# A change to a kernel

A Trainium2 kernel in raw Bass. Each change is traced through the code before it is run; then its result is given, and at the end why.

## The inputs

From the reference program:

~~~python
D_MODEL = 1024
BATCH = 1
SEQ = 512
DEPTH = 1
DEC_BATCH = 1
DEC_SEQ = 64
PAST_LEN = 512
CHUNK = 64
N_META = 16
RET_HEADS = 4
RET_DK = 64
RET_DV = 128
SWA_HEADS = 8
SWA_KV_HEADS = 2
SWA_HD = 64
WINDOW = 128
ROPE_THETA = 10000.0
N_GROUPS = 4
EXPERTS_PER_GROUP = 8
N_EXPERTS = N_GROUPS * EXPERTS_PER_GROUP
TOP_K_IN_GROUP = 2
EXPERT_FF = 256
EPS = 1e-6
NEG_INF = -1e30
RET_Q = RET_HEADS * RET_DK
RET_V = RET_HEADS * RET_DV
SWA_Q = SWA_HEADS * SWA_HD
SWA_KV = SWA_KV_HEADS * SWA_HD
MIX_WIDTH = RET_V + SWA_Q
IN_WIDTH = 2 * RET_Q + 2 * RET_V + SWA_Q + 2 * SWA_KV
SPLIT_POINTS = (RET_Q, 2 * RET_Q, 2 * RET_Q + RET_V, 2 * RET_Q + 2 * RET_V,
                2 * RET_Q + 2 * RET_V + SWA_Q, 2 * RET_Q + 2 * RET_V + SWA_Q + SWA_KV)
kernel_name = "hymba_retention_swa_hmoe_stream_step"
_drawn_inputs = setup_inputs
def setup_inputs(seed: int = 0) -> dict:
    key = jax.random.key(seed)
    ks = jax.random.split(key, 20)
    def nrm(k, shape, scale):
        return jax.random.normal(k, shape, jnp.float32) * scale
    return {
        "x_prompt": nrm(ks[0], (BATCH, SEQ, D_MODEL), 1.0),
        "x_sample": nrm(ks[1], (DEC_BATCH, DEC_SEQ, D_MODEL), 1.0),
        "cache_ret_state": nrm(ks[2], (DEPTH, DEC_BATCH, RET_HEADS, RET_DK, RET_DV), 0.1),
        "cache_swa_k": nrm(ks[3], (DEPTH, DEC_BATCH, WINDOW, SWA_KV_HEADS, SWA_HD), 1.0),
        "cache_swa_v": nrm(ks[4], (DEPTH, DEC_BATCH, WINDOW, SWA_KV_HEADS, SWA_HD), 1.0),
        "meta_tokens": nrm(ks[5], (N_META, D_MODEL), 1.0),
        "norm1_g": 1.0 + nrm(ks[6], (DEPTH, D_MODEL), 0.01),
        "w_in": nrm(ks[7], (DEPTH, D_MODEL, IN_WIDTH), D_MODEL ** -0.5),
        "q_norm_g": 1.0 + nrm(ks[8], (DEPTH, SWA_HD), 0.01),
        "k_norm_g": 1.0 + nrm(ks[9], (DEPTH, SWA_HD), 0.01),
        "ret_norm_g": 1.0 + nrm(ks[10], (DEPTH, RET_V), 0.01),
        "attn_sinks": nrm(ks[11], (DEPTH, SWA_HEADS), 0.5),
        "w_out": nrm(ks[12], (DEPTH, MIX_WIDTH, D_MODEL), MIX_WIDTH ** -0.5),
        "norm2_g": 1.0 + nrm(ks[13], (DEPTH, D_MODEL), 0.01),
        "w_group": nrm(ks[14], (DEPTH, D_MODEL, N_GROUPS), D_MODEL ** -0.5),
        "w_expert": nrm(ks[15], (DEPTH, D_MODEL, N_EXPERTS), D_MODEL ** -0.5),
        "w_gate": nrm(ks[16], (DEPTH, N_EXPERTS, D_MODEL, EXPERT_FF), D_MODEL ** -0.5),
        "w_up": nrm(ks[17], (DEPTH, N_EXPERTS, D_MODEL, EXPERT_FF), D_MODEL ** -0.5),
        "w_down": nrm(ks[18], (DEPTH, N_EXPERTS, EXPERT_FF, D_MODEL), EXPERT_FF ** -0.5),
    }
def setup_inputs(seed=0):
    import zlib
    import numpy as np
    out = dict(_drawn_inputs(seed))
    spreads = {}
    factors = {'norm1_g': 3.028,
     'q_norm_g': 8.0,
     'k_norm_g': 5.223,
     'ret_norm_g': 2.754,
     'attn_sinks': 8.0,
     'norm2_g': 3.124}
    for name, (base, spread) in spreads.items():
        noise = np.random.default_rng([zlib.crc32(name.encode()), seed]).standard_normal(out[name].shape)
        drawn = base * np.exp(spread * noise) if base else spread * noise
        out[name] = __import__('jax').numpy.asarray(drawn.astype(out[name].dtype))
    for name, factor in factors.items():
        out[name] = (out[name] * factor).astype(out[name].dtype)
    return out
~~~

## The kernel

This version passes the check below. Parts that the changes do not touch are left out, as marked.

~~~python
from contextlib import ExitStack
import numpy as np
import concourse.bass as bass
from concourse import mybir
ALU = mybir.AluOpType
ACT = mybir.ActivationFunctionType
F32 = mybir.dt.float32
F32R = mybir.dt.float32r
I32 = mybir.dt.int32
AX_X = mybir.AxisListType.X
P = 128
D = 1024
KD = D // P
SEQ, DEC, NMETA = 512, 64, 16
T_TOK = SEQ + DEC
T_ALL = T_TOK + NMETA
NT = 5
TAIL = 4
# ... lines 19 to 21 left out
QH, HD = 8, 64
# ... lines 23 to 26 left out
NG, EPG = 4, 8
NE = NG * EPG
NPAIR = NE // 2
FF = 256
CAP = 64
LEVELS = T_TOK // CAP
PER_LEVEL = 17
EPS = 1e-6
NEG = -1e30
OFF = 64.0
C_RQK, C_RV, C_RG, C_SQ, C_SKV = 0, 512, 1024, 1536, 2048
CHUNKS = [(C_SKV, 256), (C_SQ, 512), (C_RQK, 512), (C_RV, 512), (C_RG, 512)]
SKV, SQ, RQK, RV, RG = range(5)
RING = 4
OUT_K = [4, 5, 6, 7, 0, 1, 2, 3]
ORDER = [TAIL, 0, 1, 2, 3]
UNITS = [(t, g, hh) for t in ORDER for g in range(2) for hh in range(2)]
RUNITS = [(t, par) for t in ORDER for par in range(2)]
OUT0 = len(CHUNKS)
def plan():
    slots = KD * (len(CHUNKS) + 2)
    before = [[] for _ in range(slots)]
# ... lines 49 to 61 stand in the diff
    for n in range(len(UNITS)):
        s = u0 + n
        before[s + 1].append(("norm", n))
        before[s + 2].insert(0, ("pT", n))
        after[s + 2].append(("value", n))
        after[s].append(("score", n))
    for i, t in enumerate(ORDER):
        after[KD * RG + i].append(("rT", t))
    for par in range(2):
        after[KD * RG + NT + par].append(("meta_state", par))
    tail = [[] for _ in range(len(RUNITS) + 3)]
    for m, (t, par) in enumerate(RUNITS):
        if m > 1:
            tail[m].append(("rn", m - 2))
        if m:
            tail[m].append(("ro", m - 1))
        tail[m].append(("ra", m))
        if m > 1:
            tail[m].append(("rm", m - 2))
    n = len(RUNITS)
    tail[n] += [("rn", n - 2), ("ro", n - 1), ("rm", n - 2)]
    tail[n + 1] += [("rn", n - 1), ("rm", n - 1)]
    lone = KD * OUT0 + 4
    first = lone - 2
    for s in range(first, lone):
        after[s] += tail[s - first]
    tail[-1].append(("states_out",))
    for t in range(NT):
        s = KD * (OUT0 + 1) + t
        after[s].append(("square", 0, t))
        after[s].append(("hT", 0, t))
        after[s + 1].append(("logit", 0, t))
    order = []
    for s in range(slots):
        if s == lone:
            for x in tail[lone - first:]:
                order += x
        order += before[s] + [("piece", s // KD, s % KD)] + after[s]
    for t in range(NT):
        order += [("evict", OUT0 + 1, t), ("square", 1, t), ("hT", 1, t)]
        if t:
            order.append(("logit", 1, t - 1))
    order.append(("logit", 1, NT - 1))
    free, held, steps = [0, 1, 2], {}, []
    last = {"kT": "kT", "qT": "qT", "rT": "rT", "meta_state": "meta_state", "score": "value", "ra": "rm",
            "hT": "logit"}
    unit = {"score": "u", "norm": "u", "pT": "u", "value": "u", "ra": "r", "ro": "r", "rn": "r", "rm": "r"}
    for x in order:
# ... lines 110 to 113 left out
        steps.append(x + (bank,))
        if kind in last.values() and key in held:
            free.append(held.pop(key))
    return steps
def rows_of(t):
    return P if t < TAIL else DEC + NMETA
def out_rows(t):
    return P if t < TAIL else DEC
def constants():
    p = np.arange(P)
    at, cols = {}, []
    def put(name, a):
# ... lines 126 to 128 left out
        cols.append(a)
# ... lines 130 to 139 left out
    half = HD // 2
# ... lines 141 to 146 left out
    step = np.stack([p, np.where(p < DEC, p, p - DEC)], 0)[..., None] + 1.0
# ... lines 148 to 153 left out
    put("token", np.where(tok < T_TOK, tok, 0))
    put("expert_row0", np.tile(np.arange(NE) * CAP, (P, 1)))
    put("pair_row0", np.tile(np.arange(NE) % 2 * CAP, (P, 1)))
    return np.ascontiguousarray(np.concatenate(cols, 1)), at
def root_steps(eng, step, x, tmp):
    u, y, a = tmp[:, 0], tmp[:, 1], tmp[:, 2]
    step(eng.tensor_scalar(y.bitcast(I32), x.bitcast(I32), -0.5, float(0x5F1FFFF9), ALU.mult, ALU.add))
    step(eng.tensor_tensor(a, y, y, ALU.mult))
    step(eng.tensor_tensor(a, a, x, ALU.mult))
    step(eng.tensor_scalar(a, a, -0.703952253, 0.703952253 * 2.38924456, ALU.mult, ALU.add))
# ... lines 164 to 166 left out
    step(eng.tensor_scalar(a, u, 0.375, -1.25, ALU.mult, ALU.add))
    step(eng.tensor_tensor(a, a, u, ALU.mult))
    step(eng.tensor_scalar(a, a, 1.875, None, ALU.add))
    step(eng.tensor_tensor(y, a, y, ALU.mult))
    return y
def stream_step(nc, consts, x_prompt, x_sample, cache_ret_state, cache_swa_k, cache_swa_v,
# ... lines 173 to 178 left out
    hn_d = nc.dram_tensor("hn_d", [T_TOK, D], F32, kind="Internal").ap()
    y_d = nc.dram_tensor("y_d", [LEVELS * NE * CAP, D], F32, kind="Internal").ap()
# ... lines 181 to 186 left out
    with ExitStack() as ctx:
        def sb(name, shape, dt=F32):
            return ctx.enter_context(nc.sbuf_tensor(name, shape, dt))
# ... lines 190 to 204 left out
        qk_g = sb("qk_g", [P, 2, HD])
        sinks = sb("sinks", [P, QH])
        w_router = sb("w_router", [P, KD, NG + NE])
        small = sb("small", [P, 160])
# ... lines 209 to 217 stand in the diff
        ssq = sb("ssq", [P, 8])
        attn = ExitStack()
        def sba(name, shape, dt=F32):
            return attn.enter_context(nc.sbuf_tensor(name, shape, dt))
        state_p = sba("state_p", [P, 2, RDV])
        state_s = sba("state_s", [P, 2, RDV])
        rope_g = sba("rope_g", [P, 2, 2, NT, HD])
        rqk = sba("rqk", [P, NT, 512])
        rv = sba("rv", [P, NT, 512])
        gate = sba("gate", [P, NT, 512])
        sk = sba("sk", [P, NT, P])
        sv = sba("sv", [P, NT, P])
        rT = sba("rT", [P, 4, T_ALL])
# ... lines 231 to 236 left out
        h_a = sba("h_a", [P, 512])
        h_b = sba("h_b", [P, 512])
        squares = sba("squares", [P, 3, 256])
        h_sq = squares[:, :, :].rearrange("p a n -> p (a n)")[:, 0:512]
# ... lines 241 to 246 left out
        mix_lo = sba("mix_lo", [P, 4, T_ALL], F32R)
        with nc.sbuf_tensor("sq", [P, NT, 4, 2, HD], F32) as sq:
            pass
        mix_hi = sba("mix_hi", [P, NT * 512], F32R)[:, 0:4 * T_ALL].rearrange("p (j n) -> p j n", j=4)
        xT_hi = sba("xT_hi", [P, KD, T_ALL], F32R)
        xT_lo = sba("xT_lo", [P, KD, T_ALL], F32R)
        w_raw = sba("w_raw", [P, RING, 512])
        w_hi = sba("w_hi", [P, RING, 512], F32R)
        w_lo = sba("w_lo", [P, RING, 512], F32R)
# ... lines 256 to 258 left out
        xg = rows
        y_sb = sb("y_sb", [P, 2, D])
        xgT = sb("xgT", [P, 2, KD, P])
        glu = sb("glu", [P, 3, FF])
# ... lines 263 to 271 stand in the diff
        r32 = sb("r32", [P, NT, NG, EPG])
# ... lines 273 to 279 stand in the diff
        row_k = sb("row_k", [P, 2 * NT])
        row_l = sb("row_l", [P, 2 * NT])
        lvl_a = sb("lvl_a", [P, 2 * NT])
        lvl_b = sb("lvl_b", [P, 2 * NT])
# ... lines 284 to 302 left out
        raw_in = [sem(f"raw_in{s}") for s in range(RING)]
        hi_done = sem("hi_done")
        split = sem("split")
        piece_used = sem("piece_used")
# ... lines 307 to 313 left out
        acc_free = sem("acc_free")
# ... lines 315 to 319 left out
        dve_step = sem("dve_step")
        raw_sq = sem("raw_sq")
        raw_sq_used = sem("raw_sq_used")
        posted = sem("posted")
        k_ps = sem("k_ps")
        q_ps = sem("q_ps")
        r_ps = sem("r_ps")
        mix_clear = sem("mix_clear")
# ... lines 328 to 409 left out
        kv_out = sem("kv_out")
        STEPS = plan()
        nth = {}
# ... lines 413 to 421 left out
        def _(sp):
# ... lines 423 to 430 left out
            def load_piece(src, width, i, s, first):
                if not first:
                    sp.wait_ge(split, i - RING + 1)
                sp.dma_start(w_raw[:, s, 0:width], src).then_inc(raw_in[s], 16)
            for c, (col, width) in enumerate(CHUNKS):
                if c == 0:
                    for k in range(KD):
                        load_piece(w_in_v[:, k, col:col + width], width, k, k % RING, k < RING)
                    continue
                with sp.Fori(0, KD // RING) as r:
                    for s in range(RING):
                        k = r * RING + s
                        load_piece(w_in_v[:, bass.ds(k, 1), col:col + width].rearrange("p o n -> p (o n)"),
                                   width, k + KD * c, s, False)
            for n in range(2):
                for j, k in enumerate(OUT_K):
                    load_piece(w_out_v[:, k, n * 512:n * 512 + 512], 512, KD * (len(CHUNKS) + n) + j,
                               j % RING, False)
# ... lines 449 to 452 left out
            sp.wait_ge(kv_out, 16 * 6)
            sp.wait_ge(st_out, 16 * 4)
            def load_pair(p, u, first):
                if not first:
                    sp.wait_ge(gu_ps, p - 1)
                for e in range(2):
                    for m, v in enumerate((gate_v, up_v)):
                        sp.dma_start(w_moe[:, u, e, m, :], v[bass.ds(p * 2 + e, 1)].rearrange("o p n -> p (o n)")
                                     ).then_inc(gu_in[u], 16)
                if not first:
# ... lines 463 to 468 left out
            with sp.Fori(1, NPAIR // 2) as i:
# ... lines 470 to 472 left out
            n_most = sp.value_load(most_i[0:1, 0:1], min_val=0, max_val=T_TOK)
            with sp.If(n_most > CAP):
                sp.wait_ge(y_ps, NPAIR)
                with sp.Fori(1, LEVELS) as lv:
                    with sp.Fori(0, NPAIR) as p:
                        it = (lv - 1) * NPAIR + p
                        sp.wait_ge(L_y, it + 1)
                        for e in range(2):
                            for m, v in enumerate((gate_v, up_v, down_v)):
# ... lines 482 to 494 left out
        def _(pool):
            rt = w_router[:, :, :]
            def alone():
                pool.sem_inc(pool_pass, 1)
            pool.dma_start(g2_both[:, :, :], norm2_g).then_inc(g_in, 16)
            pool.dma_start(retgT[:, :], ret_norm_g).then_inc(g_in, 16)
            pool.dma_start(qk_g[:, 0, :], q_norm_g.to_broadcast([P, HD])).then_inc(g_in, 16)
# ... lines 502 to 521 stand in the diff
                steps[0] += 1
                pool.wait_ge(root_step, steps[0])
            for m, b in [x[1:] for x in STEPS if x[0] == "ro"]:
                R = out_rows(RUNITS[m][0])
                pool.wait_ge(ms_ready, m + 1)
                root_steps(nc.gpsimd, step, ms_r[0:R, b, :], root_r[0:R, b])
# ... lines 528 to 534 stand in the diff
                    alone()
                nc.gpsimd.tensor_copy(idx_now[:, u, :], idx[:, bass.ds(p, 1)]).then_inc(idx_c, 1)
                pool.wait_ge(idx_c, p + 1)
                if not first:
                    alone()
# ... lines 540 to 547 left out
            with pool.Fori(1, NPAIR // 2) as i:
# ... lines 549 to 551 left out
            n_most = pool.value_load(most_i[0:1, 0:1], min_val=0, max_val=T_TOK)
            with pool.If(n_most > CAP):
                pool.wait_ge(xg_ps, NPAIR)
                with pool.Fori(1, LEVELS) as lv:
                    pool.wait_ge(L_idx, lv)
                    alone()
                    with pool.Fori(0, NPAIR) as p:
                        it = (lv - 1) * NPAIR + p
                        pool.wait_ge(L_xt, it + 1)
                        alone()
                        nc.gpsimd.tensor_copy(idx_now[:, 0, :], idx[:, bass.ds(p, 1)]).then_inc(L_col, 1)
                        pool.wait_ge(L_col, it + 1)
                        alone()
# ... lines 565 to 567 left out
            def fetch(levels):
                for t in range(NT):
                    for k in range(2):
                        n = out_rows(t)
                        pool.indirect_dma_start(out=y_tok[0:n, t, k, :], out_offset=None,
                                                in_=y_d[0:levels * NE * CAP, :],
# ... lines 574 to 585 left out
        def _(pe):
# ... lines 587 to 593 left out
            for t in range(NT):
                pe.wait_ge(x_in[t], 16 if t < TAIL else 32)
                R = rows_of(t)
# ... lines 597 to 608 left out
            def piece(c, kk, b):
                n = KD * c + kk
                s = n % RING
                pe.wait_ge(split, n + 1)
                width = CHUNKS[c][1] if c < OUT0 else 512
                if c < OUT0:
                    a_hi, a_lo = xT_hi[:, kk, :], xT_lo[:, kk, :]
                elif kk < 4:
                    a_hi, a_lo = mix_hi[:, kk, :], mix_lo[:, kk, :]
                    if c == OUT0:
                        pe.wait_ge(mix_clear, 1)
                        pe.wait_ge(o_hi, len(UNITS) - 3 + kk)
                        pe.wait_ge(o_lo, len(UNITS) - 3 + kk)
                else:
                    a_hi, a_lo = xT_hi[:, kk - 4, :], xT_lo[:, kk - 4, :]
                    if c == OUT0 and kk == 4:
                        pe.wait_ge(rm_hi, len(RUNITS))
                        pe.wait_ge(rm_lo, len(RUNITS))
                for t in range(NT):
                    R = rows_of(t)
                    if kk == 0 and c > 0:
                        pe.wait_ge(acc_free, nth["evict", c - 1, t])
                    for j, (a, w) in enumerate(((a_hi, w_hi), (a_hi, w_lo), (a_lo, w_hi))):
                        l = mm(acc[0:R, t, 0:width], a[:, P * t:P * t + R], w[:, s, 0:width],
                               start=(kk == 0 and j == 0), stop=(kk == KD - 1 and j == 2))
                    if kk == KD - 1:
                        l.then_inc(acc_done, 1)
                    elif t == NT - 1:
                        l.then_inc(piece_used, 1)
                if kk == KD - 1:
                    pe.wait_ge(acc_done, NT * (c + 1))
                    pe.sem_inc(piece_used, 1)
            def kT(t, b):
                R = rows_of(t)
                take(b)
                pe.wait_ge(posted, nth["post", SKV, t])
# ... lines 645 to 650 left out
            def qT(t, b):
                R = rows_of(t)
                take(b)
                pe.wait_ge(posted, nth["post", SQ, t])
# ... lines 655 to 657 left out
                l.then_inc(q_ps, 1)
                busy[b] = [(qT_ev, nth["qT", t])]
            def rT_(t, b):
                R = rows_of(t)
                take(b)
                pe.wait_ge(posted, nth["post", RQK, t])
# ... lines 664 to 668 left out
            def score(i, b):
                t, g, hh = UNITS[i]
                take(b)
                pe.wait_ge(qT_ev, nth["qT", t])
# ... lines 673 to 729 left out
            def meta_state(par, b):
                take(b)
                pe.wait_ge(acc_free, nth["evict", RV, TAIL])
                pe.wait_ge(posted, nth["post", RQK, TAIL])
                outer(DEC, NMETA, TAIL, par, b)
                busy[b] = [(st_new, st_nth["meta_state", par])]
            def ret_scores(m, b):
# ... lines 737 to 740 left out
                pe.wait_ge(rT_ev, nth["rT", t])
# ... lines 742 to 776 left out
            def hid_T(n, t, b):
                R = out_rows(t)
                take(b)
                pe.wait_ge(acc_free, nth["evict", OUT0 + n, t])
# ... lines 781 to 785 left out
            def logit(n, t, b):
                R = out_rows(t)
                pe.wait_ge(hT_ev, nth["hT", n, t])
# ... lines 789 to 793 left out
            does = {"piece": piece, "kT": kT, "qT": qT, "rT": rT_, "score": score, "pT": probs_T,
# ... lines 795 to 842 left out
            def first_half(p, u, rnd, first):
                if not first:
                    pe.wait_ge(xg_ev, p)
                rows_T(p, u, rnd * 16 + 16).then_inc(xg_ps, 1)
                pe.wait_ge(xg_ev, p + 1)
                pe.wait_ge(gu_in[u], rnd * 64 + 64)
                gate_up(u, u, u).then_inc(gu_ps, 1)
            def second_half(p, u, rnd, first):
# ... lines 851 to 853 left out
                pe.wait_ge(dn_in[u], rnd * 32 + 32)
                if not first:
# ... lines 856 to 858 left out
            pe.wait_ge(acc_free, NT * (OUT0 + 2))
# ... lines 860 to 862 left out
            with pe.Fori(1, NPAIR // 2) as i:
# ... lines 864 to 869 left out
            n_most = pe.value_load(most_i[0:1, 0:1], min_val=0, max_val=T_TOK)
            with pe.If(n_most > CAP):
                pe.wait_ge(y_ev, NPAIR)
                pe.sem_inc(L_xt, 1)
                pe.sem_inc(L_y, 1)
                with pe.Fori(1, LEVELS) as lv:
                    pe.wait_ge(L_oh, lv)
                    find_rows().then_inc(L_ips, 1)
                    with pe.Fori(0, NPAIR) as p:
# ... lines 879 to 890 left out
        def _(act):
            af = nc.scalar.activation
            steps = [0]
            def step(ins):
                ins.then_inc(act_step, 1)
                steps[0] += 1
                act.wait_ge(act_step, steps[0])
            squared = [0]
# ... lines 899 to 906 left out
            for t in range(NT):
                R = rows_of(t)
# ... lines 909 to 913 left out
                step(af(rqk[0:R, 0:2, :].rearrange("p a n -> p (a n)"), x_sb[0:R, t, :], ACT.Square,
                        accum_out=ssq[0:R, t:t + 1]))
                for half in range(2):
                    n += 1
                    act.wait_ge(xt_part, n)
                    nc.scalar.copy(xT_hi[:, 4 * half:4 * half + 4, P * t:P * t + R],
                                   part[:, half, :, 0:R]).then_inc(xt_hi, 1)
            act.wait_ge(rstd_ready, 1)
            def evict(c, t, b):
                if c >= OUT0:
                    return
                R = rows_of(t)
                r1 = rstd1[0:R, t:t + 1]
                act.wait_ge(acc_done, NT * c + t + 1)
                if c == SKV:
                    af(sk[0:R, t, :], acc[0:R, t, 0:P], ACT.Copy, scale=r1)
                    af(sv[0:R, t, :], acc[0:R, t, P:2 * P], ACT.Copy, scale=r1).then_inc(acc_free, 1)
                    return
# ... lines 932 to 952 stand in the diff
                act.dma_start(v_shift[64:128, :, :], sv[0:64, 0:4, :]).then_inc(shift_in, 16)
                act.dma_start(v_shift[0:64, 1:4, :], sv[64:128, 0:3, :]).then_inc(shift_in, 16)
                act.dma_start(own[0:64, :, 0, :], sv[0:64, 0:4, :]).then_inc(shift_in, 16)
                act.dma_start(own[0:64, :, 1, :], sv[64:128, 0:4, :]).then_inc(shift_in, 16)
            def keys_out(b):
                act.wait_ge(posted, NT)
                for out_p, out_s, rows_, old in ((k_prompt, k_sample, sk, ck), (v_prompt, v_sample, sv, cv)):
                    op = out_p.rearrange("o b w g d -> (o b w) (g d)")
                    os = out_s.rearrange("o b w g d -> (o b w) (g d)")
                    act.dma_start(op, rows_[:, 3, :]).then_inc(kv_out, 16)
                    act.dma_start(os[DEC:, :], rows_[0:DEC, TAIL, :]).then_inc(kv_out, 16)
                    act.dma_start(os[0:WINDOW - DEC, :], old[DEC:, :]).then_inc(kv_out, 16)
            def kT(t, b):
                R = rows_of(t)
                act.wait_ge(k_ps, nth["kT", t])
                if t == TAIL:
                    nc.scalar.copy(skT[:, CACHE0:CACHE0 + P], side[:, b, P:2 * P])
                nc.scalar.copy(skT[:, P * t:P * t + R], side[:, b, 0:R]).then_inc(kT_ev, 1)
            def rT_(t, b):
                R = rows_of(t)
                act.wait_ge(r_ps, nth["rT", t])
                nc.scalar.copy(rT[:, :, P * t:P * t + R],
                               side[:, b, :].rearrange("p (j n) -> p j n", j=4)[:, :, 0:R]).then_inc(rT_ev, 1)
            def score(i, b):
                R = out_rows(UNITS[i][0])
                act.wait_ge(s_max, i + 1)
                for hl in range(2):
                    af(probs[0:R, b, hl, :], side[0:R, b, 256 * hl:256 * hl + KEYS], ACT.Exp,
                       scale=HD ** -0.5, bias=soft[0:R, b, 2 + hl:3 + hl], accum_out=soft[0:R, b, 4 + hl:5 + hl])
                af(soft[0:R, b, 8:10], soft[0:R, b, 6:8], ACT.Exp).then_inc(s_exp, 1)
            def probs_T(i, b):
                R = out_rows(UNITS[i][0])
                act.wait_ge(pT_ps, i + 1)
                nc.scalar.copy(probsT[:, b, 0, :, 0:R],
                               side[:, b, 0:2 * P].rearrange("p (j n) -> p j n", j=2)[:, :, 0:R])
                nc.scalar.copy(probsT[0:CH + NMETA, b, 1, :, 0:R],
                               side[0:CH + NMETA, b, 2 * P:].rearrange("p (j n) -> p j n", j=2)[:, :, 0:R]
                               ).then_inc(pT_ev, 1)
            def value(i, b):
# ... lines 992 to 994 left out
                if i == 0:
                    act.wait_ge(mix_clear, 1)
                nc.scalar.copy(mix_hi[:, 2 * g + hh, P * t:P * t + R], side[:, b, 0:R]).then_inc(o_hi, 1)
            def ret_out(m, b):
                R = out_rows(RUNITS[m][0])
                act.wait_ge(ro_ps, m + 1)
                af(squares[0:R, b, :], side[0:R, b, 2 * P:], ACT.Square).then_inc(ro_sq, 1)
            def ret_T(m, b):
# ... lines 1003 to 1005 left out
                nc.scalar.copy(xT_hi[:, par:4:2, P * t:P * t + R], part_r[:, b, :, 0:R]).then_inc(rm_hi, 1)
# ... lines 1007 to 1012 left out
            def square(n, t, b):
                R = out_rows(t)
                act.wait_ge(acc_free, nth["evict", OUT0 + n, t])
                act.wait_ge(ssq_clear, 2)
                if nth["square", n, t] > 1:
# ... lines 1018 to 1024 stand in the diff
                if kind in does:
                    does[kind](*args)
            act.wait_ge(rstd2_rdy, 1)
            for t in range(NT):
# ... lines 1029 to 1032 left out
                af(rows[0:R, b, :], x_sb[0:R, t, :], ACT.Copy, scale=rstd2[0:R, t:t + 1]).then_inc(hn_rows, 1)
# ... lines 1034 to 1036 left out
            step(af(r4b[:, :, :], r4[:, :, :], ACT.Exp))
            act.sem_inc(r_expd, 1)
            act.wait_ge(r_exp, 2)
            af(small[:, 20:25], small[:, 25:30], ACT.Exp).then_inc(r_expd, 1)
            def pair_out(p, u, rnd, first):
                act.wait_ge(y_ps, p + 1)
                if not first:
                    act.wait_ge(y_out[u], rnd * 16)
                step_free(nc.scalar.copy(y_sb[:, u, :], acc[:, 2:4, :].rearrange("p b n -> p (b n)")), p)
# ... lines 1046 to 1050 left out
            def pair_exp(p, u, first):
                act.wait_ge(gu_ps, p + 1)
                if not first:
                    act.wait_ge(e_act, p)
                af(glu[:, 0, :], acc[:, u, 0:FF], ACT.Exp, scale=-1.0).then_inc(e_exp, 1)
# ... lines 1056 to 1061 left out
            with act.Fori(1, NPAIR // 2 - 1) as i:
# ... lines 1063 to 1068 left out
            n_most = act.value_load(most_i[0:1, 0:1], min_val=0, max_val=T_TOK)
            with act.If(n_most > CAP):
                act.wait_ge(y_out[0], 8 * NPAIR)
                act.sem_inc(L_ye, 1)
                act.sem_inc(L_out, 16)
                with act.Fori(1, LEVELS) as lv:
                    with act.Fori(0, NPAIR) as p:
                        it = (lv - 1) * NPAIR + p
                        act.wait_ge(L_gu, it + 1)
                        af(glu[:, 0, :], acc[:, 0, 0:FF], ACT.Exp, scale=-1.0).then_inc(L_ex, 1)
                        act.wait_ge(L_y, it + 2)
                        act.wait_ge(L_out, it * 16 + 16)
                        nc.scalar.copy(y_sb[:, 0, :], acc[:, 2:4, :].rearrange("p b n -> p (b n)")).then_inc(L_ye, 1)
# ... lines 1082 to 1085 left out
        def _(dve):
            tt = nc.vector.tensor_tensor
            ts = nc.vector.tensor_scalar
            stt = nc.vector.scalar_tensor_tensor
            red = nc.vector.tensor_reduce
            steps = [0]
            def step(ins):
                ins.then_inc(dve_step, 1)
                steps[0] += 1
                dve.wait_ge(dve_step, steps[0])
            def inv_root(n, R=P):
# ... lines 1097 to 1102 stand in the diff
            n = 0
            for t in range(NT):
                R = rows_of(t)
                for half in range(2):
# ... lines 1107 to 1120 left out
            step(ts(ms[:, 0:NT], ssq[:, 0:NT], 1.0 / D, EPS, ALU.mult, ALU.add))
            step(nc.vector.tensor_copy(rstd1[:, :], inv_root(NT)))
            dve.sem_inc(rstd_ready, 1)
            dve.wait_ge(g_in, 16 * 6)
            for a in range(2):
                g = qk_g[:, a:a + 1, :].to_broadcast([P, NT, HD])
                step(tt(rope_g[:, a, 0], cos_t, g, ALU.mult))
                h = HD // 2
# ... lines 1129 to 1132 left out
            def rope(src, nh, R, cos, sin):
                h = HD // 2
                s = src.rearrange("p (n d) -> p n d", n=nh)
                a = h_a[0:R, 0:nh * HD].rearrange("p (n d) -> p n d", n=nh)
                b = h_b[0:R, 0:nh * HD].rearrange("p (n d) -> p n d", n=nh)
                step(tt(a, s, cos.unsqueeze(1).to_broadcast([R, nh, HD]), ALU.mult))
                step(tt(b[:, :, 0:h], s[:, :, h:], sin[:, 0:h].unsqueeze(1).to_broadcast([R, nh, h]), ALU.mult))
                step(tt(b[:, :, h:], s[:, :, 0:h], sin[:, h:].unsqueeze(1).to_broadcast([R, nh, h]), ALU.mult))
# ... lines 1141 to 1146 stand in the diff
                if c == RG:
                    squared[0] += 1
                    dve.wait_ge(raw_sq, squared[0])
                    step(ts(h_a[0:R, :], h_sq[0:R, :], 1.0, None, ALU.add))
                    dve.sem_inc(raw_sq_used, 1)
                    step(nc.vector.reciprocal(h_b[0:R, :], h_a[0:R, :]))
                    tt(gate[0:R, t, :], gate[0:R, t, :], h_b[0:R, :], ALU.mult).then_inc(posted, 1)
                    return
                if c == RQK:
                    raw = rqk[0:R, t, :]
                    a = rope(raw, 8, R, cos_t[0:R, t], sin_t[0:R, t])
                    tt(raw.rearrange("p (n d) -> p n d", n=8), a,
                       ret_scale[0:R, t // TAIL, :].unsqueeze(2).to_broadcast([R, 8, HD]), ALU.mult
# ... lines 1160 to 1173 stand in the diff
                    tt(raw.rearrange("p (n d) -> p n d", n=2), a, r, ALU.mult).then_inc(posted, 1)
                    return
                for g in range(2):
                    l = tt(sq[0:R, t, :, g, :], a[:, 4 * g:4 * g + 4, :],
                           factor[:, 4 * g:4 * g + 4].unsqueeze(2).to_broadcast([R, 4, HD]), ALU.mult)
                l.then_inc(posted, 1)
            def meta_v(b):
                dve.wait_ge(acc_free, NT)
# ... lines 1182 to 1184 left out
            def qT(t, b):
                R = rows_of(t)
                dve.wait_ge(q_ps, nth["qT", t])
                nc.vector.tensor_copy(sqT[:, :, P * t:P * t + R],
                                      side[:, b, :].rearrange("p (j n) -> p j n", j=4)[:, :, 0:R]
                                      ).then_inc(qT_ev, 1)
            def score(i, b):
                t, g, hh = UNITS[i]
                R = out_rows(t)
                if i == 0:
                    dve.wait_ge(q_ps, NT)
                    nc.vector.memset(mix_hi[:, :, T_TOK:].bitcast(F32), 0.0)
                    nc.vector.memset(mix_lo[:, :, T_TOK:].bitcast(F32), 0.0).then_inc(mix_clear, 1)
                dve.wait_ge(s_ps, i + 1)
                s2 = side[:, b, :].rearrange("p (h n) -> p h n", h=2)
                if t == 0:
                    nc.vector.memset(s2[0:64, :, 0:WINDOW], NEG)
                    step(nc.vector.memset(s2[64:128, :, 0:CH], NEG))
                sink = sinks[0:R, 4 * g + 2 * hh:4 * g + 2 * hh + 2]
                v = soft[0:R, b, :]
                step(red(v[:, 0:2], s2[0:R, :, 0:KEYS], AX_X, ALU.max))
                step(stt(out=v[:, 0:2], in0=v[:, 0:2], scalar=HD ** -0.5, in1=sink, op0=ALU.mult, op1=ALU.max))
                ts(v[:, 2:4], v[:, 0:2], -1.0, None, ALU.mult)
                tt(v[:, 6:8], sink, v[:, 0:2], ALU.subtract).then_inc(s_max, 1)
            def norm(i, b):
# ... lines 1210 to 1212 left out
                step(tt(v[:, 10:12], v[:, 4:6], v[:, 8:10], ALU.add))
                step(nc.vector.reciprocal(v[:, 12:14], v[:, 10:12]))
                tt(probs[0:R, b], probs[0:R, b], v[:, 12:14].unsqueeze(2).to_broadcast([R, 2, KEYS]), ALU.mult
                   ).then_inc(s_prob, 1)
            def value(i, b):
                t, g, hh = UNITS[i]
                R = out_rows(t)
                dve.wait_ge(o_hi, i + 1)
                tok = slice(P * t, P * t + R)
                tt(mix_lo[:, 2 * g + hh, tok], side[:, b, 0:R], mix_hi[:, 2 * g + hh, tok].bitcast(F32),
                   ALU.subtract).then_inc(o_lo, 1)
            def ps_state(par, b):
                return side[64 * par:64 * par + 64, b, 0:2 * P].rearrange("p (i v) -> p i v", i=2)
            def meta_state(par, b):
# ... lines 1227 to 1236 left out
            def ret_out(m, b):
# ... lines 1238 to 1244 left out
                step(tt(tmp, ps_state(par, b), state[hs], ALU.add))
                tt(state[hs], tmp, decay[hs, t // TAIL, :].unsqueeze(2).to_broadcast([64, 2, RDV]), ALU.mult
                   ).then_inc(st_new, 1)
                step(red(ssq[0:R, 0:2], squares[0:R, b, :].rearrange("p (j n) -> p j n", j=2), AX_X, ALU.add))
                ts(ms_r[0:R, b, :], ssq[0:R, 0:2], 1.0 / RDV, EPS, ALU.mult, ALU.add).then_inc(ms_ready, 1)
            def ret_norm(m, b):
                t, par = RUNITS[m]
                R = out_rows(t)
                dve.wait_ge(posted, nth["post", RG, t])
                a = h_a[0:R, 0:2 * P].rearrange("p (j n) -> p j n", j=2)
                g2 = gate[0:R, t, :].rearrange("p (j q n) -> p j q n", j=2, q=2)[:, :, par, :]
# ... lines 1256 to 1268 left out
            def evict(c, t, b):
                if c < OUT0:
                    return
                R = out_rows(t)
                cols = slice(512 * (c - OUT0), 512 * (c - OUT0) + 512)
                dve.wait_ge(acc_done, NT * c + t + 1)
                tt(x_sb[0:R, t, cols], x_sb[0:R, t, cols], acc[0:R, t, :], ALU.add).then_inc(acc_free, 1)
            def hid_T(n, t, b):
                R = out_rows(t)
                dve.wait_ge(hT_ps, nth["hT", n, t])
# ... lines 1279 to 1281 left out
            def logit(n, t, b):
                R = out_rows(t)
                if n == 0 and t == 0:
                    step(nc.vector.memset(logits[:, :, :], 0.0))
                dve.wait_ge(lg_ps, nth["logit", n, t])
                ps = side[0:R, b, 0:NG + NE]
                if n == 0:
# ... lines 1289 to 1295 stand in the diff
                if kind in does:
                    does[kind](*args)
            dve.wait_ge(sq2, 2 * NT)
            step(tt(ms[:, 0:NT], ssq2[:, 0, :], ssq2[:, 1, :], ALU.add))
            step(ts(ms[:, 0:NT], ms[:, 0:NT], 1.0 / D, EPS, ALU.mult, ALU.add))
            step(nc.vector.tensor_copy(rstd2[:, :], inv_root(NT)))
            dve.sem_inc(rstd2_rdy, 1)
            dve.wait_ge(lg_ev, 2 * NT)
            step(tt(logits[:, :, :], logits[:, :, :], rstd2[:, :].unsqueeze(2).to_broadcast([P, NT, NG + NE]),
# ... lines 1305 to 1309 left out
            def first_of(oh_out, vals, top, n):
                c = cand[:, :, 0:n]
                step(tt(c, vals, wide(top, n), ALU.is_equal))
                step(ts(small[:, 100:100 + n], iota[:, 0:n], -OFF, None, ALU.add))
                step(tt(c, c, small[:, 100:100 + n].unsqueeze(1).to_broadcast([P, NT, n]), ALU.mult))
                step(red(col(120), c, AX_X, ALU.min))
                step(tt(oh_out, c, wide(col(120), n), ALU.is_equal))
            step(red(col(30), gl, AX_X, ALU.max))
            step(tt(r4[:, :, :], gl, wide(col(30), NG), ALU.subtract))
            dve.sem_inc(r_exp, 1)
            first_of(oh_g[:, :, :], gl, col(30), NG)
            e4 = logits[:, :, NG:].rearrange("p t (g e) -> p t g e", g=NG)
            for t in range(NT):
                step(tt(r32[:, t], e4[:, t], oh_g[:, t, :].unsqueeze(2).to_broadcast([P, NG, EPG]), ALU.mult))
            step(red(el[:, :, :], r32[:, :, :, :].rearrange("p t g e -> p t e g"), AX_X, ALU.add))
            step(red(col(35), el[:, :, :], AX_X, ALU.max))
            first_of(oh_e[:, 0], el[:, :, :], col(35), EPG)
            step(stt(out=el2[:, :, :], in0=oh_e[:, 0], scalar=NEG, in1=el[:, :, :], op0=ALU.mult, op1=ALU.add))
            step(red(col(40), el2[:, :, :], AX_X, ALU.max))
            first_of(oh_e[:, 1], el2[:, :, :], col(40), EPG)
            step(tt(col(25), col(40), col(35), ALU.subtract))
            dve.sem_inc(r_exp, 1)
            for k in range(2):
                for g in range(NG):
                    step(tt(oh[:, k, :, EPG * g:EPG * g + EPG], oh_e[:, k],
                            wide(oh_g[:, :, g], EPG), ALU.mult))
            step(tt(chosen[:, :, :], oh[:, 0], oh[:, 1], ALU.add))
            step(nc.vector.memset(chosen[DEC:, TAIL, :], 0.0))
            dve.sem_inc(m_ready, 1)
            dve.wait_ge(r_expd, 2)
            step(red(col(50), r4b[:, :, :], AX_X, ALU.add))
            step(ts(col(55), col(20), 1.0, None, ALU.add))
# ... lines 1342 to 1344 left out
            for k in range(2):
                for t in range(NT):
                    o2 = oh[:, k, t, :].rearrange("p (a b) -> p a b", b=2)
                    j = k * NT + t
                    step(tt(pair_tok[:, j, :], o2[:, :, 0], o2[:, :, 1], ALU.add))
                    step(ts(pair_tok[:, j, :], pair_tok[:, j, :], const("token")[:, t:t + 1], None, ALU.mult))
            dve.wait_ge(rank_ps, 1)
            step(nc.vector.tensor_copy(rank[:, :, :], side3[:, 0:NE * NT].rearrange("p (t e) -> p t e", t=NT)))
            step(red(most[:, :], side3[:, NE * NT:NE * NT + NE], AX_X, ALU.max))
            step(nc.vector.tensor_copy(most_i[:, :], most[:, :]))
            e_row = const("expert_row0").unsqueeze(1).to_broadcast([P, NT, NE])
            p_row = const("pair_row0").unsqueeze(1).to_broadcast([P, NT, NE])
            def pick(dst, values):
                for k in range(2):
                    step(tt(tmp_k[:, k], oh[:, k], values, ALU.mult))
                step(red(dst, tmp_k[:, :, :, :].rearrange("p k t e -> p (k t) e"), AX_X, ALU.add))
            pick(rank_k[:, :], rank[:, :, :])
# ... lines 1362 to 1364 left out
            step(ts(slot_i[:, :], slot_i[:, :], CAP.bit_length() - 1, None, ALU.logical_shift_right))
            step(nc.vector.tensor_copy(lvl_a[:, :], slot_i[:, :]))
            step(tt(slot_f[:, :], slot_f[:, :], rank_k[:, :], ALU.add))
            step(stt(out=slot_f[:, :], in0=lvl_a[:, :], scalar=float((NE - 1) * CAP), in1=slot_f[:, :],
                     op0=ALU.mult, op1=ALU.add))
            step(nc.vector.tensor_copy(slot_i[:, :], slot_f[:, :]))
            step(tt(row_k[:, :], row_k[:, :], rank_k[:, :], ALU.add))
            step(nc.vector.memset(level0[:, :], 0.0))
            def rows_of_level(one):
                one(ts(lvl_a[:, :], rank_k[:, :], level0[:, 0:1], None, ALU.subtract))
                one(ts(lvl_b[:, :], lvl_a[:, :], float(CAP), 1000.0, ALU.is_ge, ALU.mult))
                one(ts(lvl_a[:, :], lvl_a[:, :], 0.0, 1000.0, ALU.is_lt, ALU.mult))
                one(tt(lvl_a[:, :], lvl_a[:, :], lvl_b[:, :], ALU.add))
                one(tt(lvl_a[:, :], lvl_a[:, :], row_k[:, :], ALU.add))
                one(ts(row_l[:, :], lvl_a[:, :], level0[:, 0:1], None, ALU.subtract))
# ... lines 1380 to 1382 left out
            dve.sem_inc(oh_ready, 1)
            dve.wait_ge(idx_ps, 1)
            step(nc.vector.tensor_copy(idx[:, :], side3[:, 256:256 + NPAIR]))
            dve.sem_inc(slots_ready, 1)
            dve.sem_inc(idx_ready, 1)
# ... lines 1388 to 1393 left out
            def glu_steps(u, wait):
                ts(glu[:, 1, :], glu[:, 0, :], 1.0, None, ALU.add).then_inc(glu_step, 1)
# ... lines 1396 to 1426 left out
            with dve.If(n_most > CAP):
                with dve.Fori(1, LEVELS) as lv:
# ... lines 1429 to 1436 left out
                    dve.sem_inc(L_oh, 1)
# ... lines 1438 to 1450 left out
            for t in range(NT):
# ... lines 1452 to 1456 left out
                dve.sem_inc(y_fin, 1)
# ... lines 1458 to 1462 left out
def kernel(**inputs):
# ... lines 1464 to 1470 left out
    args.append(nc.dram_tensor("in_consts_dram", table.shape, _mybir.dt.float32, kind="ExternalInput").ap())
    for name in _INS:
# ... lines 1473 to 1481 left out
        args.append(nc.dram_tensor(f"in_{name}_dram", a.shape, _mybir.dt.from_np(a.dtype), kind="ExternalInput").ap())
    for i, shape in enumerate(_OUTS):
        args.append(nc.dram_tensor(f"out_{i}_dram", shape, _mybir.dt.float32, kind="ExternalOutput").ap())
# ... lines 1485 to 1487 left out
~~~

## The check

Each version is built for the chip and then run in the instruction-level simulator with its race detector on. The run must end, and the outputs must be finite and agree with the reference within bounds. A version can fail by a data race, a semaphore race, a deadlock, NaN or inf, wrong values, a read of memory that it has not written, or a refusal by the build. The simulator fills memory that was never written with NaN and refuses most reads of bytes that still belong to an earlier tile.

## Change 1, to the kernel above

~~~diff
--- before.py
+++ after.py
@@ -49,13 +49,16 @@
     after = [[] for _ in range(slots)]
     for c in range(len(CHUNKS) + 1):
         after[KD * c + KD - 1] += [("evict", c, t) for t in range(NT)]
+    for c in (SKV, SQ):
+        after[KD * c + KD] += [("sums", c, t) for t in range(NT)] + [("root", c)]
     for i, t in enumerate(ORDER):
-        after[KD * SQ + i].append(("post", SKV, t))
-        after[KD * SQ + i + 1].append(("kT", t))
-        after[KD * RQK + i].append(("post", SQ, t))
-        after[KD * RQK + i + 1].append(("qT", t))
+        after[KD * SQ + i + 1].append(("post", SKV, t))
+        after[KD * RQK + i + 1].append(("post", SQ, t))
         after[KD * RV + i].append(("post", RQK, t))
         after[KD * OUT0 + i // 2].append(("post", RG, t))
+    for i, t in enumerate(ORDER):
+        after[KD * SQ + i + 3].append(("kT", t))
+        after[KD * RQK + i + 3].append(("qT", t))
     after[KD * SQ - 1].append(("meta_v",))
     after[KD * RQK - 1].append(("kv_out",))
     u0 = KD * RQK + 4
@@ -209,9 +212,10 @@
         soft = sb("soft", [P, 3, 16])
         ssq2 = sb("ssq2", [P, 2, NT])
         rstd2 = sb("rstd2", [P, NT])
-        ms = sb("ms", [P, 8])
-        xsq = sb("xsq", [P, 512])
-        root = sb("root", [P, 3, 8])
+        ms = sb("ms", [P, NT * QH])
+        root = sb("root", [P, 3, NT * QH])
+        ssq_qk = sb("ssq_qk", [P, NT * QH])
+        rstd_qk = sb("rstd_qk", [P, NT * QH])
         ms_r = sb("ms_r", [P, 3, 2])
         root_r = sb("root_r", [P, 3, 3, 2])
         rstd1 = sb("rstd1", [P, NT])
@@ -263,9 +267,11 @@
         actv = sb("actv", [P, FF])
         actT = sb("actT", [P, 2, P])
         chosen = sb("chosen", [P, NT, NE])
-        rank = sb("rank", [P, NT, NE])
+        oh_e = sb("oh_e", [P, 2, NT, EPG])
         hnT = sb("hnT", [P, 3, 4, P])
         logits = sb("logits", [P, NT, NG + NE])
+        xsq = sb("xsq", [P, 512])
+        rank = sb("rank", [P, NT, NE])
         r4 = sb("r4", [P, NT, NG])
         r4b = sb("r4b", [P, NT, NG])
         oh_g = sb("oh_g", [P, NT, NG])
@@ -273,7 +279,6 @@
         el = sb("el", [P, NT, EPG])
         el2 = sb("el2", [P, NT, EPG])
         cand = sb("cand", [P, NT, EPG])
-        oh_e = sb("oh_e", [P, 2, NT, EPG])
         oh = sb("oh", [P, 2, NT, NE])
         tmp_k = sb("tmp_k", [P, 2, NT, NE])
         rank_k = sb("rank_k", [P, 2 * NT])
@@ -502,20 +507,15 @@
             pool.dma_start(qk_g[:, 1, :], k_norm_g.to_broadcast([P, HD])).then_inc(g_in, 16)
             pool.dma_start(sinks[:, :], attn_sinks.to_broadcast([P, QH])).then_inc(g_in, 16)
             pool.dma_start(w_router[:, :, :], w_group).then_inc(g_in, 16)
-            def split_piece(i, s, rnd, width, first):
-                pool.wait_ge(raw_in[s], (rnd + 1) * 16)
-                if not first:
-                    pool.wait_ge(piece_used, i - RING + 1)
-                    alone()
-                nc.gpsimd.tensor_copy(w_hi[:, s, 0:width], w_raw[:, s, 0:width]).then_inc(hi_done, 1)
+            def split_piece(i, s, width):
                 pool.wait_ge(hi_done, i + 1)
                 nc.gpsimd.tensor_tensor(w_lo[:, s, 0:width], w_raw[:, s, 0:width],
                                         w_hi[:, s, 0:width].bitcast(F32), ALU.subtract).then_inc(split, 1)
             for k in range(KD):
-                split_piece(k, k % RING, k // RING, CHUNKS[0][1], k < RING)
+                split_piece(k, k % RING, CHUNKS[0][1])
             with pool.Fori(2, 2 * OUT0 + 2) as r:
                 for s in range(RING):
-                    split_piece(r * RING + s, s, r, 512, False)
+                    split_piece(r * RING + s, s, 512)
             steps = [0]
             def step(ins):
                 ins.then_inc(root_step, 1)
@@ -528,7 +528,7 @@
                 pool.sem_inc(root_ready, 1)
             with pool.Fori(2 * OUT0 + 2, 2 * (OUT0 + 2)) as r:
                 for s in range(RING):
-                    split_piece(r * RING + s, s, r, 512, False)
+                    split_piece(r * RING + s, s, 512)
             def gather(p, u, first):
                 if not first:
                     pool.wait_ge(xg_ps, p - 1)
@@ -932,21 +932,35 @@
                 dst = {SQ: sq[0:R, t].rearrange("p h g d -> p (h g d)"), RQK: rqk[0:R, t, :],
                        RV: rv[0:R, t, :], RG: gate[0:R, t, :]}[c]
                 af(dst, acc[0:R, t, :], ACT.Copy, scale=r1).then_inc(acc_free, 1)
-            def post(c, t, b):
+            def squares_of(c, t, b):
                 R = rows_of(t)
                 act.wait_ge(acc_free, nth["evict", c, t])
-                if c == RQK:
-                    return
                 if squared[0]:
                     act.wait_ge(raw_sq_used, squared[0])
                 squared[0] += 1
-                if c == RG:
-                    af(h_sq[0:R, :], gate[0:R, t, :], ACT.Exp, scale=-1.0).then_inc(raw_sq, 1)
-                elif c == SKV:
+                if c == SKV:
                     af(h_sq[0:R, 0:P], sk[0:R, t, :], ACT.Square).then_inc(raw_sq, 1)
                 else:
                     af(h_sq[0:R, :], sq[0:R, t].rearrange("p h g d -> p (h g d)"), ACT.Square
                        ).then_inc(raw_sq, 1)
+            def post(c, t, b):
+                if c != RG:
+                    return
+                R = rows_of(t)
+                act.wait_ge(acc_free, nth["evict", c, t])
+                act.wait_ge(raw_sq_used, squared[0])
+                squared[0] += 1
+                af(h_sq[0:R, :], gate[0:R, t, :], ACT.Exp, scale=-1.0).then_inc(raw_sq, 1)
+            def high(n):
+                if n >= KD * (OUT0 + 2):
+                    return
+                s, width = n % RING, CHUNKS[0][1] if n < KD else 512
+                act.wait_ge(raw_in[s], 16 * (n // RING + 1))
+                if n >= RING:
+                    act.wait_ge(piece_used, n - RING + 1)
+                nc.scalar.copy(w_hi[:, s, 0:width], w_raw[:, s, 0:width]).then_inc(hi_done, 1)
+            def piece(c, kk, b):
+                high(KD * c + kk + RING - 1)
             def meta_v(b):
                 act.wait_ge(acc_free, NT)
                 own = v_own[:, :, :].rearrange("p (t c) d -> p t c d", c=2)
@@ -1018,7 +1032,10 @@
                     act.wait_ge(sq2, nth["square", n, t] - 1)
                 af(xsq[0:R, :], x_sb[0:R, t, 512 * n:512 * n + 512], ACT.Square,
                    accum_out=ssq2[0:R, n, t:t + 1]).then_inc(sq2, 1)
-            does = {"evict": evict, "post": post, "meta_v": meta_v, "kv_out": keys_out, "kT": kT, "rT": rT_,
+            for n in range(RING - 1):
+                high(n)
+            does = {"piece": piece, "evict": evict, "sums": squares_of, "post": post, "meta_v": meta_v,
+                    "kv_out": keys_out, "kT": kT, "rT": rT_,
                     "score": score, "pT": probs_T, "value": value, "ro": ret_out, "rm": ret_T,
                     "states_out": states_out, "square": square}
             for kind, *args in STEPS:
@@ -1097,6 +1114,7 @@
                 return root_steps(nc.vector, step, ms[0:R, 0:n], root[0:R, :, 0:n])
             step(nc.vector.memset(ssq[:, :], 1.0))
             dve.sem_inc(ssq_clear, 1)
+            step(nc.vector.memset(ssq_qk[:, :], 1.0))
             step(nc.vector.memset(ssq2[:, :, :], 1.0))
             dve.sem_inc(ssq_clear, 1)
             dve.wait_ge(c_in, 32)
@@ -1141,6 +1159,17 @@
                 step(tt(a, a, b, ALU.add))
                 return a
             squared = [0]
+            def sums(c, t, b):
+                R, nh = rows_of(t), 2 if c == SKV else QH
+                squared[0] += 1
+                dve.wait_ge(raw_sq, squared[0])
+                step(red(ssq_qk[0:R, nh * t:nh * t + nh],
+                         h_sq[0:R, 0:nh * HD].rearrange("p (n d) -> p n d", n=nh), AX_X, ALU.add))
+                dve.sem_inc(raw_sq_used, 1)
+            def factors(c, b):
+                n = NT * (2 if c == SKV else QH)
+                step(ts(ms[:, 0:n], ssq_qk[:, 0:n], 1.0 / HD, EPS, ALU.mult, ALU.add))
+                step(nc.vector.tensor_copy(rstd_qk[:, 0:n], inv_root(n)))
             def post(c, t, b):
                 R = rows_of(t)
                 dve.wait_ge(acc_free, nth["evict", c, t])
@@ -1160,14 +1189,8 @@
                        ).then_inc(posted, 1)
                     return
                 nh, kind = (2, 1) if c == SKV else (QH, 0)
-                w = nh * HD
-                squared[0] += 1
-                dve.wait_ge(raw_sq, squared[0])
-                step(red(ssq[0:R, 0:nh], h_sq[0:R, 0:w].rearrange("p (n d) -> p n d", n=nh), AX_X, ALU.add))
-                dve.sem_inc(raw_sq_used, 1)
-                step(ts(ms[0:R, 0:nh], ssq[0:R, 0:nh], 1.0 / HD, EPS, ALU.mult, ALU.add))
+                factor = rstd_qk[0:R, nh * t:nh * t + nh]
                 raw = sk[0:R, t, :] if c == SKV else sq[0:R, t].rearrange("p h g d -> p (h g d)")
-                factor = inv_root(nh, R)
                 a = rope(raw, nh, R, rope_g[0:R, kind, 0, t], rope_g[0:R, kind, 1, t])
                 if c == SKV:
                     r = factor.unsqueeze(2).to_broadcast([R, nh, HD])
@@ -1289,7 +1312,7 @@
                     nc.vector.tensor_copy(logits[0:R, t, :], ps).then_inc(lg_ev, 1)
                 else:
                     tt(logits[0:R, t, :], logits[0:R, t, :], ps, ALU.add).then_inc(lg_ev, 1)
-            does = {"evict": evict, "post": post, "meta_v": meta_v, "qT": qT, "score": score, "norm": norm,
+            does = {"evict": evict, "sums": sums, "root": factors, "post": post, "meta_v": meta_v, "qT": qT, "score": score, "norm": norm,
                     "value": value, "meta_state": meta_state, "ra": ret_scores, "ro": ret_out,
                     "rn": ret_norm, "rm": ret_T, "hT": hid_T, "logit": logit}
             for kind, *args in STEPS:
~~~

### Trace

1. The diff, in order.
 - plan(): new "sums" and "root" steps in after[KD*c+KD] for SKV and SQ. "post" SKV/SQ moves one slot later and "kT"/"qT" move two.
 - SBUF: `ms` goes from 8 to 40 columns and `root` from 3x8 to 3x40. `ssq_qk` and `rstd_qk` are new (40 each). `xsq`, `rank` and `oh_e` change place.
 - Pool: `split_piece` loses the `raw_in` wait, the `piece_used` wait, `alone()` and the copy into `w_hi`. It keeps `hi_done` and the subtract.
 - ACT: `squares_of`, a shortened `post`, and `high(n)` with `raw_in`, `piece_used`, the `w_hi` copy and `hi_done`. `piece` calls `high(KD*c+kk+RING-1)`. Three `high` calls precede the loop.
 - DVE: memset of `ssq_qk`, then `sums`, `factors`, and a `post` that reads `rstd_qk`.

2. New DVE data. `ssq_qk` is set to 1.0 on all partitions and 40 columns before any read, so the unwritten rows 80..127 of TAIL are defined. `sums` for SKV writes columns 2t..2t+1, and `factors` uses n = 10. For SQ the columns are 8t..8t+7 and n = 40, which fits `ms` and `root`. `inv_root` ends in y, copied to `rstd_qk` through `step`, which waits for completion, before the posts read it. All operands are F32 in SBUF; legal.

3. Is `squared` still matched between ACT and DVE? ACT counts 1..5 (SKV), 6..10 (SQ), 11..15 (RG). DVE counts the same in the same STEPS order. ACT waits `raw_sq_used` >= squared[0] before each overwrite of `h_sq`. For RG the first wait is 10, and DVE gives its tenth in `sums` SQ, at slot KD*RQK. Matched.

4. Moved steps. SKV "post" sits at slots 9..13 and kT at 11..15. SQ "post" is at 17..21 and qT at 19..23. score 0 (TAIL) is at u0 = 20, qT TAIL at 19. score 4 (tile 0) is at 24, and its qT at 20. `keys_out` in after[15] waits `posted` >= 5; the SKV posts are exactly the first five. RQK posts begin at 24, after 21. Order holds.

5. Ring handoff, first trips. `high(0..2)` waits raw_in[0..2] >= 16. ACT step piece 0 calls `high(3)`, needing raw_in[3] >= 16. Piece 1 calls `high(4)`: slot 0, raw_in[0] >= 32, piece_used >= 1. SP loads piece 4 after split >= 1. PE piece 0 needs split >= 1, given by Pool after hi_done >= 1. These close without a cycle.

6. Does the removed `piece_used` wait leave Pool's `w_lo` write unordered against PE's reads? For piece n, ACT waited piece_used >= n-3 before the copy that raises `hi_done` to n+1, and Pool waits for that value. The engine-attached increment fires at completion, so the order passes through ACT. `w_raw` likewise: SP reloads on `split`, which follows both readers. Middle trip n = 20: piece_used >= 17, raw_in[0] >= 96; consistent.

7. Pool's program order near the retention tail. `with pool.Fori(2, 2 * OUT0 + 2) as r` with OUT0 = 5 runs r = 2..11, pieces 8..47. Only after it does `for m, b in [... "ro"]` wait `ms_ready`, run `root_steps` and do `pool.sem_inc(root_ready, 1)`. So the first root needs the split of piece 47, whose `split_piece` waits hi_done >= 48.

8. When does ACT raise `hi_done` to 48? That is `high(47)`, called from step "piece" with KD*c+kk = 44, since 44+3 = 47. At piece 43 it calls `high(46)`, giving 47.

9. Where does the tail stand? `lone = KD * OUT0 + 4` = 44 and `first` = 42. after[42] takes tail[0] = ra 0, and after[43] takes tail[1] = ro 0, ra 1. In the order loop, `if s == lone:` adds tail[2:] before `before[s] + [("piece", ...)]`. tail[2] is rn 0, ro 1, ra 2, rm 0. So every "rm", and "rn", comes before ("piece", 5, 4).

10. Does ACT block in that tail? ACT's `does` has "rm": `ret_T`, which copies `part_r` into `xT_hi`. Its wait is in left-out lines 1003 to 1005. But the transposed block comes from PE, fed by DVE's `ret_norm`, which normalises with the reciprocal roots Pool writes in `root_r`. That wait is also left out (1256 to 1268), yet the printed pair `ms_ready` / `root_ready` gives it. PE printed independently: piece 44 waits `rm_hi` >= 10, so ACT must supply all ten copies.

11. Closing the circle with values. ACT at rm 0 waits for PE's transpose of unit 0. PE waits for DVE's rn 0. DVE waits for root 0 from Pool. Pool sits in r = 11, s = 3 at `pool.wait_ge(hi_done, i + 1)` with i = 47, needing 48. `hi_done` is 47, since `high(47)` stands behind rm 0 on ACT's in-order stream. No other line increments `hi_done` after the removed Pool copy.

12. Did the old order avoid it? Formerly Pool made the copy itself on piece_used >= 44, which PE reaches after piece 43, before the tail. That matches `lone` = 44 exactly. Now the same slot is one ACT step too late. Could SP matter? Piece 47's load waits split >= 44, already met; `raw_in[3]` arrives, but nobody consumes it.

13. Remaining places. SBUF change before the attn region: +208 floats for ms, root and the two new buffers, -512 for `xsq`, so the lower part shrinks. `xsq` now lies over former attn bytes and is first written at slot 48; what lies there depends on unprinted lines, and slot 48 is never reached. WAR on `rstd_qk` by `factors` SQ follows the last SKV post by many completed DVE steps.

14. Weighing. The data handoffs of steps 2 to 6 hold. The cycle ACT → PE → DVE → Pool → ACT at piece 47 lies in fixed program orders, so timing cannot avoid it, and it is met before the `xsq` writes. The forecast is a deadlock in the retention tail.

Verdict before the run: it deadlocks (chance of passing: 4 in 100).

### Result

The version failed with a data race.

~~~text
RaceCondition: Single-core race (core 0)
WRITE(h_a) without proper synchronization with prior op READ(h_a) which is DVE instruction #67, but this WRITE is only synchronized with DVE instructions through #66.
Prior Instruction I-4068 : DVE TensorTensor wait:S[dve_step]>=44 out=[dt.float32@sk_set+512:[[640, 80], [1, 128]]] in=[dt.float32@h_a_set:[[512, 80], [1, 128]], dt.float32@rstd_qk_set+8:[[40, 80], [1, 2], [0, 64]]] op=AluOpType.mult  update:S[posted]++1
Current Instruction I-4070 : DVE TensorTensor wait:S[acc_free]>=1 out=[dt.float32@h_a_set:[[512, 128], [1, 128]]] in=[dt.float32@sk_set:[[640, 128], [1, 128]], dt.float32@rope_g_set+640:[[1280, 128], [0, 2], [1, 64]]] op=AluOpType.mult  update:S[dve_step]++1
~~~

## Trying a fix

I-4068 is the last multiply of an SKV post: it reads `h_a` and raises only `posted`. I-4070 is the next post's first `rope` write of `h_a`; DVE has waited on itself only through #66. Formerly the `red` and root instructions, each under `step`, stood between; the change moved them into `sums` and `factors`. SQ posts have the same gap. `post` must wait for its predecessor's `posted`, which covers every caller. Two cycles also need mending. Steps 7 to 12 give one: `high(47)` must precede "rm" 0, and "ro" 0 follows piece 43. The other: DVE's score 0, slot 20, waits `q_ps` >= 5, but the last SQ post now sits at 21. PE's "pT" 0, slot 22, needs DVE too, so "qT" must end at 21.

~~~diff
--- before.py
+++ after.py
@@ -54,10 +54,10 @@
     for i, t in enumerate(ORDER):
         after[KD * SQ + i + 1].append(("post", SKV, t))
-        after[KD * RQK + i + 1].append(("post", SQ, t))
+        after[KD * RQK + i].append(("post", SQ, t))
         after[KD * RV + i].append(("post", RQK, t))
         after[KD * OUT0 + i // 2].append(("post", RG, t))
     for i, t in enumerate(ORDER):
         after[KD * SQ + i + 3].append(("kT", t))
-        after[KD * RQK + i + 3].append(("qT", t))
+        after[KD * RQK + i + 1].append(("qT", t))
     after[KD * SQ - 1].append(("meta_v",))
     after[KD * RQK - 1].append(("kv_out",))
@@ -961,5 +961,6 @@
                 nc.scalar.copy(w_hi[:, s, 0:width], w_raw[:, s, 0:width]).then_inc(hi_done, 1)
             def piece(c, kk, b):
-                high(KD * c + kk + RING - 1)
+                if (c, kk) != (OUT0, 4):
+                    high(KD * c + kk + RING - 1)
             def meta_v(b):
                 act.wait_ge(acc_free, NT)
@@ -1014,4 +1015,6 @@
                 act.wait_ge(ro_ps, m + 1)
                 af(squares[0:R, b, :], side[0:R, b, 2 * P:], ACT.Square).then_inc(ro_sq, 1)
+                if m == 0:
+                    high(KD * OUT0 + 4 + RING - 1)
             def ret_T(m, b):
                 t, par = RUNITS[m]
@@ -1173,4 +1176,6 @@
             def post(c, t, b):
                 R = rows_of(t)
+                if nth["post", c, t] > 1:
+                    dve.wait_ge(posted, nth["post", c, t] - 1)
                 dve.wait_ge(acc_free, nth["evict", c, t])
                 if c == RG:
~~~

The wait on `posted` covers the last read of `h_a` in every post. SQ posts at slots 16 to 20 follow `sums` and `root` of slot 16, and score 0 then finds its five transposes reachable. `high(47)` needs `piece_used` >= 44, which PE gives after piece 43, so Pool reaches the roots; piece 44 skips the call and `hi_done` stays in order. The main remaining risk is the moved `xsq` over former attn bytes, whose order rests on left-out lines. Chance of passing: 77 in 100.

The patched version passed the check.

The patched version passed in the simulator and was not run on a chip. The pass confirms the five edits together; neither deadlock was shown by a run. The patch cures the race, since the wait reaches the last read of `h_a`. RG posts get it too without using `rope`; placed just before the two `rope` calls in `post`, it would spare them. Given up are the later slots of the SQ posts and `qT`.

## Why change 1 failed

The deciding rule shows in the message: a DVE write needs a wait or an explicit drain that covers the earlier DVE instruction's read, even on one engine. Before the change, the waits of stepped instructions ahead of `rope` in the next SKV or SQ post supplied it by completing after the unstepped reader. The Trainium skill's page "VectorE: DVE Perf Modes" measures a stale same-engine read-after-write. This race is a write-after-read and no run on a chip is shown here, so harm on a chip is unclear.

The trace in hindsight. Step 1 did not list the steps removed from the DVE `post`, and no step visited `h_a` across two posts. For a DVE write after a DVE read, step 13 checked `rstd_qk` only. Setting the unstepped last `tt` beside the first `step(tt(a, s, ...))` of `rope` would have shown the race at slot 10.

Step 4's "Order holds" is also false: it placed the last SQ post at 21 and score 0 at 20, but did not ask what score 0 waits for. That deadlock lies ahead of the one forecast. Step 14 carries the error on where it says that steps 2 to 6 hold, and where it has the tail's cycle be the one that is met. The patched version lacks it, with SQ posts at slots 16 to 20 and `qT` at 17 to 21.

The cycle of steps 7 to 11 looks real, though the waits of "rn" and "rm" in it are in left-out lines and are inferred, and no run showed it, since the race came first. The patched version lacks it too, because `high(47)` runs with "ro" 0 in slot 43, before the tail's "rm" 0.

To carry over. When a change removes stepped instructions from a repeated DVE block, check every scratch buffer the block reuses: the last unstepped reader of one trip against the first writer of the next. When posts move later, recheck each wait that demands all of them.
